# A change to a kernel

A Trainium2 kernel in raw Bass for eight cores. Each change is traced through the code before it is run; then its result is given, and at the end why.

## The reference

~~~python
import jax, jax.numpy as jnp
from jax import lax
import numpy as np
D_MODEL = 2048
BATCH = 4
SEQ = 2048
DEPTH = 1
CHUNK = 64
PLE_DIM = 256
EPS = 1e-6
MIX_A = D_MODEL // 2
CONV_GROUPS = 8
CONV_WIDTH = 3
MIX_B = D_MODEL // 2
GLA_HEADS = 4
GLA_DK_TOTAL = MIX_B // 2
GLA_DK = GLA_DK_TOTAL // GLA_HEADS
GLA_DV = MIX_B // GLA_HEADS
GLA_GATE_RANK = 16
GLA_TAU = 16.0
D_FF = ((8 * D_MODEL // 3 + 255) // 256) * 256
IN_SPLITS = (MIX_A, MIX_A, MIX_A,
             GLA_DK_TOTAL, GLA_DK_TOTAL, MIX_B, MIX_B, GLA_GATE_RANK,
             D_MODEL, D_MODEL)
IN_COLS = sum(IN_SPLITS)
kernel_name = "hybrid_shortconv_gla_gated_merge_block"
def rms_norm(x, gain):
    xf = x.astype(jnp.float32)
    y = xf * lax.rsqrt(jnp.mean(xf * xf, axis=-1, keepdims=True) + EPS)
    return (y * gain.astype(jnp.float32)).astype(x.dtype)
def short_conv_branch(u_x, u_b, u_c, conv_w, w_out):
    u = u_c * u_x
    y = lax.conv_general_dilated(
        u, conv_w[:, None, :].astype(u.dtype), window_strides=(1,),
        padding=[(CONV_WIDTH - 1, 0)],
        dimension_numbers=('NWC', 'WIO', 'NWC'),
        feature_group_count=MIX_A)
    return (u_b * y) @ w_out
def gla_branch(q, k, v, og, a_lr, w_alpha_up, b_alpha_up, head_gain, w_out):
    out_dtype = v.dtype
    bsz, seq = q.shape[0], q.shape[1]
    n = seq // CHUNK
    f32 = jnp.float32
    z = a_lr.astype(f32) @ w_alpha_up.astype(f32) + b_alpha_up.astype(f32)
    log_a = jax.nn.log_sigmoid(z) / GLA_TAU
    shp_k = (bsz, n, CHUNK, GLA_HEADS, GLA_DK)
    q = q.astype(f32).reshape(shp_k) * (GLA_DK ** -0.5)
    k = k.astype(f32).reshape(shp_k)
    v = v.astype(f32).reshape(bsz, n, CHUNK, GLA_HEADS, GLA_DV)
    b = jnp.cumsum(log_a.reshape(shp_k), axis=2)
    b_last = b[:, :, -1:]
    mid = b[:, :, CHUNK // 2:CHUNK // 2 + 1]
    a_fwd = jnp.einsum('bnthd,bnshd->bnhts', q * jnp.exp(b - mid), k * jnp.exp(mid - b))
    a_rev = jnp.einsum('bnthd,bnshd->bnhts', q * jnp.exp(mid - b), k * jnp.exp(b - mid))
    lower = jnp.tril(jnp.ones((CHUNK, CHUNK), dtype=bool))
    att = jnp.where(lower, a_fwd, a_rev)
    o_intra = jnp.einsum('bnhts,bnshv->bnthv', att, v)
    u_c = jnp.einsum('bnshd,bnshv->bnhdv', k * jnp.exp(b_last - b), v)
    decay = jnp.exp(b_last[:, :, 0])
    def step(state, inp):
        dec, upd = inp
        return dec[..., None] * state + upd, state
    s0 = jnp.zeros((bsz, GLA_HEADS, GLA_DK, GLA_DV), f32)
    _, s_in = lax.scan(step, s0, (jnp.moveaxis(decay, 1, 0), jnp.moveaxis(u_c, 1, 0)))
    s_in = jnp.moveaxis(s_in, 0, 1)
    o_inter = jnp.einsum('bnthd,bnhdv->bnthv', q * jnp.exp(b), s_in)
    o = (o_intra + o_inter).reshape(bsz, seq, GLA_HEADS, GLA_DV)
    o = o * lax.rsqrt(jnp.mean(o * o, axis=-1, keepdims=True) + EPS) * head_gain.astype(f32)
    o = o.reshape(bsz, seq, MIX_B) * jax.nn.silu(og.astype(f32))
    return o.astype(out_dtype) @ w_out
def setup_inputs(seed: int = 0) -> dict:
    key = jax.random.key(seed)
    ks = jax.random.split(key, 24)
    f32 = jnp.float32
    def nrm(k, shape, scale):
        return jax.random.normal(k, shape, f32) * scale
    def gain(k, dim):
        return 1.0 + 0.05 * jax.random.normal(k, (DEPTH, dim), f32)
    return {
        "x": nrm(ks[0], (BATCH, SEQ, D_MODEL), 1.0),
        "p": nrm(ks[1], (DEPTH, BATCH, SEQ, PLE_DIM), 1.0),
        "w_in": nrm(ks[2], (DEPTH, D_MODEL, IN_COLS), D_MODEL ** -0.5),
        "conv_w": nrm(ks[3], (DEPTH, CONV_WIDTH, MIX_A), CONV_WIDTH ** -0.5),
        "w_a_out": nrm(ks[4], (DEPTH, MIX_A, D_MODEL), MIX_A ** -0.5),
        "w_alpha_up": nrm(ks[5], (DEPTH, GLA_GATE_RANK, GLA_DK_TOTAL), GLA_GATE_RANK ** -0.5),
        "b_alpha_up": nrm(ks[6], (DEPTH, GLA_DK_TOTAL), 0.1),
        "gla_head_gain": gain(ks[7], GLA_DV),
        "w_b_out": nrm(ks[8], (DEPTH, MIX_B, D_MODEL), MIX_B ** -0.5),
        "w_mix_out": nrm(ks[9], (DEPTH, D_MODEL, D_MODEL), D_MODEL ** -0.5),
        "g_pre_mix": gain(ks[10], D_MODEL),
        "g_post_mix": gain(ks[11], D_MODEL),
        "g_pre_ffn": gain(ks[12], D_MODEL),
        "g_post_ffn": gain(ks[13], D_MODEL),
        "w_ff_gate": nrm(ks[14], (DEPTH, D_MODEL, D_FF), D_MODEL ** -0.5),
        "w_ff_up": nrm(ks[15], (DEPTH, D_MODEL, D_FF), D_MODEL ** -0.5),
        "w_ff_down": nrm(ks[16], (DEPTH, D_FF, D_MODEL), D_FF ** -0.5),
        "g_pre_ple": gain(ks[17], D_MODEL),
        "g_post_ple": gain(ks[18], D_MODEL),
        "w_ple_gate": nrm(ks[19], (DEPTH, D_MODEL, D_MODEL), D_MODEL ** -0.5),
        "w_ple_proj": nrm(ks[20], (DEPTH, PLE_DIM, D_MODEL), PLE_DIM ** -0.5),
    }
def reference(x, p, w_in, conv_w, w_a_out, w_alpha_up, b_alpha_up, gla_head_gain,
              w_b_out, w_mix_out, g_pre_mix, g_post_mix, g_pre_ffn, g_post_ffn,
              w_ff_gate, w_ff_up, w_ff_down, g_pre_ple, g_post_ple,
              w_ple_gate, w_ple_proj):
    split_idx = [int(c) for c in np.cumsum(IN_SPLITS)[:-1]]
    for i in range(DEPTH):
        h = rms_norm(x, g_pre_mix[i])
        proj = h @ w_in[i]
        (a_x, a_b, a_c, q, k, v, og, a_lr, gate_a, gate_b) = jnp.split(proj, split_idx, axis=-1)
        y_a = short_conv_branch(a_x, a_b, a_c, conv_w[i], w_a_out[i])
        y_b = gla_branch(q, k, v, og, a_lr, w_alpha_up[i], b_alpha_up[i],
                         gla_head_gain[i], w_b_out[i])
        mix = jax.nn.sigmoid(gate_a) * y_a + jax.nn.sigmoid(gate_b) * y_b
        x = x + rms_norm(mix @ w_mix_out[i], g_post_mix[i])
        h = rms_norm(x, g_pre_ffn[i])
        f = (jax.nn.silu(h @ w_ff_gate[i]) * (h @ w_ff_up[i])) @ w_ff_down[i]
        x = x + rms_norm(f, g_post_ffn[i])
        h = rms_norm(x, g_pre_ple[i])
        e = jax.nn.sigmoid(h @ w_ple_gate[i]) * (p[i] @ w_ple_proj[i])
        x = x + rms_norm(e, g_post_ple[i])
    return x
~~~

## The kernel

This version passes the check below. Parts that the changes do not touch are left out, as marked.

~~~python
import numpy as np
from contextlib import ExitStack
import ml_dtypes
import concourse.bass as bass
import concourse.mybir as mybir
from concourse.bass_utils import run_bass_kernel_spmd
F32 = mybir.dt.float32
BF16 = mybir.dt.bfloat16
AF = mybir.ActivationFunctionType
ALU = mybir.AluOpType
D = 2048
DFF = 5632
NTOK = 1024
# ... lines 14 to 17 left out
RING = 36864
# ... lines 19 to 24 left out
    def __init__(self, name, base=None):
        self.name = name
        self.w = {}
        self.r = {}
        self.base = dict(base) if base else {}
# ... lines 30 to 34 left out
class Eng:
    def __init__(self, name, sem):
        self.name = name
        self.sem = sem
        self.count = 0
        self.waited = {}
        self.prog = []
class Prog:
    def __init__(self, nc):
        self.nc = nc
        self.semcount = {}
        self.engs = {
            "pe": Eng("pe", "c_pe"),
            "act": Eng("act", "c_act"),
            "dve": Eng("dve", "c_dve"),
            "sp": Eng("sp", None),
            "pool": Eng("pool", None),
        }
        self.semnames = ["c_pe", "c_act", "c_dve"]
# ... lines 54 to 62 left out
    def _needs(self, E, reads, writes, partw):
# ... lines 64 to 74 left out
        for s, v in need.items():
            if E.name == "pe" and s == "c_pe":
                continue
            if E.waited.get(s, 0) < v:
                waits.append((s, v))
# ... lines 80 to 91 left out
    def emit(self, en, fn, reads=(), writes=(), partw=(), inc=True):
        E = self.engs[en]
        reads, writes, partw = self._flat(reads), self._flat(writes), self._flat(partw)
# ... lines 95 to 99 left out
        waits = self._needs(E, reads, writes, partw)
# ... lines 101 to 108 left out
        E.prog.append((waits, fn, incs))
        self._mark(ev, reads, writes, partw)
    def dma(self, en, sem, fn, reads=(), writes=(), partw=()):
        E = self.engs[en]
        if sem not in self.semcount:
            self.semcount[sem] = 0
            self.semnames.append(sem)
        reads, writes, partw = self._flat(reads), self._flat(writes), self._flat(partw)
        waits = self._needs(E, reads, writes, partw)
        self.semcount[sem] += 16
        ev = (sem, self.semcount[sem])
        E.prog.append((waits, fn, [(sem, 16)]))
        self._mark(ev, reads, writes, partw)
    def final_wait(self, en, sems):
        E = self.engs[en]
        waits = [(s, self.semcount[s]) for s in sems if self.semcount.get(s, 0) > 0]
        E.prog.append((waits, None, []))
    def replay(self):
        nc = self.nc
        with ExitStack() as st:
            H = {}
            for s in self.semnames:
                H[s] = st.enter_context(nc.semaphore(s))
# ... lines 132 to 147 left out
class Region:
    def __init__(self, lo, hi, ap, base):
        self.lo, self.hi, self.ap, self.base = lo, hi, ap, base
        self.bufs = []
    def buf(self, name):
        b = Buf(name, self.base)
        self.bufs.append(b)
        return b
class Mem:
    def __init__(self, nc, nbytes):
        self.t = nc.alloc_sbuf_tensor("arena", [128, nbytes // 4], F32)
        self.free = [(0, nbytes)]
        self.past = []
    def view(self, lo, nbytes, dt, pat=None, **kw):
        v = self.t[:, lo // 4:(lo + nbytes) // 4]
        if dt != F32:
            v = v.bitcast(dt)
        return v.rearrange(pat, **kw) if pat is not None else v
    def events(self, lo, hi):
        base = {}
        for a, b, bufs in self.past:
            if a < hi and lo < b:
                for x in bufs:
                    merge(base, x.all_events())
        return base
    def take(self, nbytes, dt=F32, pat=None, top=False, **kw):
        need = (nbytes + 63) // 64 * 64
        holes = sorted(self.free, reverse=top)
        for a, b in holes:
            if b - a >= need:
                lo = b - need if top else a
                self.free.remove((a, b))
                if lo > a:
                    self.free.append((a, lo))
                if lo + need < b:
# ... lines 183 to 188 stand in the diff
            self.free.append((r.lo, r.hi))
        merged = []
        for a, b in sorted(self.free):
            if merged and merged[-1][1] == a:
                merged[-1] = (merged[-1][0], b)
            else:
                merged.append((a, b))
        self.free = merged
def build_program():
    nc = bass.Bass("TRN2", target_bir_lowering=False)
    P = Prog(nc)
    def din(name, shape, dt=F32):
        return nc.dram_tensor(name, list(shape), dt, kind="ExternalInput").ap()
    x_d = din("x", [NTOK, D])
    xp_d = din("xp", [NTOK, D])
    p_d = din("p", [NTOK, 256])
# ... lines 205 to 211 left out
    w_mix = din("w_mix", [4, 128, 8192])
    w_ffu = din("w_ffu", [44, 128, 4096])
    w_fd = din("w_fd", [4, 128, 44 * 512])
    w_ple = din("w_ple", [4, 128, 9216])
    gcol_d = din("gcol", [128, 48])
    gpost_d = din("gpost", [3, D])
    convw_d = din("convw", [128, 24])
    waug_d = din("waug", [33, 512])
    hg_d = din("hg", [1, 256])
    ident_d = din("ident", [128, 128], BF16)
    mfr_d = din("mfr", [128, 256], BF16)
# ... lines 223 to 230 stand in the diff
        def __init__(self, which):
            self.which = which
            self.n = 0
        def next(self):
            i = self.which[self.n % len(self.which)]
            self.n += 1
            return banks[i], bankbufs[i]
    every = Banks(list(range(8)))
    dense = Banks([0, 1, 2, 3])
    little = Banks([4, 5, 6, 7])
# ... lines 241 to 252 stand in the diff
    hstat = const(8 * 4 * 4, F32, "p (a b) -> p a b", a=8)
    nbt = const(64, F32)
# ... lines 255 to 261 stand in the diff
    hstb = [Buf(f"hst{i}") for i in range(8)]
    nbb = [Buf(f"nb{h}") for h in range(4)]
    uhb = Buf("uh")
    hThb = Buf("hTh")
    ring = {"at": 0, "n": 0, "live": []}
    wsems = [Buf(f"wsem{j}") for j in range(6)]
    def wload(src):
        n = src.shape[-1]
        nbytes = (n * 2 + 63) // 64 * 64
        if ring["at"] + nbytes > RING:
            ring["at"] = 0
        lo, hi = ring["at"], ring["at"] + nbytes
# ... lines 274 to 281 left out
        buf = Buf("w", base)
        ring["live"] = kept + [(lo, hi, buf)]
        flat = M.view(ring_lo + lo, n * 2, BF16)
        j = ring["n"] % len(wsems)
        ring["n"] += 1
        P.dma("pool", f"w{j}", lambda e: e.dma_start(out=flat, in_=src, max_dma_last_dim=8192), writes=[buf, wsems[j]])
        return flat, buf
    def wfixed(region, name, src):
        b = region.buf(name)
        P.dma("pool", f"wf_{name}", lambda e: e.dma_start(out=region.ap, in_=src, max_dma_last_dim=8192), writes=[b])
        return b
    def k3(flat, k):
        return flat.rearrange("p (k c) -> p k c", k=k)
    def act(out, in_, func, reads, writes=(), partw=(), **kw):
        P.emit("act", lambda e: e.activation(out=out, in_=in_, func=func, **kw), reads=reads, writes=writes, partw=partw)
    def tt(out, in0, in1, op, reads, writes=(), partw=()):
        P.emit("dve", lambda e: e.tensor_tensor(out=out, in0=in0, in1=in1, op=op), reads=reads, writes=writes, partw=partw)
    def stt(out, in0, scalar, in1, op0, op1, reads, writes=(), partw=()):
        P.emit("dve", lambda e: e.scalar_tensor_tensor(out=out, in0=in0, scalar=scalar, in1=in1, op0=op0, op1=op1), reads=reads, writes=writes, partw=partw)
    def mm(out_ap, bb, pairs, reads, first=True, start=True, stop=True):
        n = len(pairs)
        for j, (l, r) in enumerate(pairs):
            P.emit("pe", lambda e, l=l, r=r, j=j: e.matmul(out_ap, lhsT=l, rhs=r, start=(start and j == 0), stop=(stop and j == n - 1)),
                   reads=reads if j == 0 else (), writes=[bb] if (j == 0 and first) else (),
                   partw=[bb] if (j == 0 and not first) else (), inc=(j == n - 1))
    def transposes(bk, bb, ins, reads):
        ptv = bk[:, :].bitcast(BF16)
        n = len(ins)
        for j, a in enumerate(ins):
            P.emit("pe", lambda e, j=j, a=a: e.transpose(out=ptv[:, j * 128:(j + 1) * 128], in_=a, identity=ident),
                   reads=list(reads) + [cb] if j == 0 else (), writes=[bb] if j == 0 else (), inc=(j == n - 1))
        return ptv
    def rstd_ops(st, sb, n):
        act(st[:, 1:2], st[:, 0:1], AF.Ln, [sb], [sb], scale=1.0 / n, bias=EPS)
        act(st[:, 2:3], st[:, 1:2], AF.Exp, [sb], [sb], scale=-0.5)
    for dst, src in [(ident, ident_d), (gcol, gcol_d.rearrange("p (a b) -> p a b", a=3)),
                     (mfr, mfr_d.rearrange("p (a b) -> p a b", a=2)),
                     (convw, convw_d.rearrange("p (a b) -> p a b", a=8)),
                     (waug[0:33, :], waug_d), (cmask, cm_d)]:
# ... lines 321 to 324 left out
    class Stage:
        def __init__(self, name, n, nbytes, dt):
            self.regs = [M.take(nbytes, dt) for _ in range(n)]
            self.bufs = [r.buf(f"{name}{j}") for j, r in enumerate(self.regs)]
            self.name = name
            self.n = 0
        def next(self):
            j = self.n % len(self.regs)
            self.n += 1
            return j, self.regs[j].ap, self.bufs[j]
        def drop(self):
            M.drop(*self.regs)
    def load_tile(stage, src, row, reads=()):
        j, ap, b = stage.next()
        P.dma("sp", f"ld_{stage.name}{j}", lambda e: e.dma_start(out=ap, in_=src[row:row + 128, :]), reads=reads, writes=[b])
        return ap, b
    def norm_stat(i, x, xbuf, xn, xnb):
        act(xn, x, AF.Square, [xbuf], [xnb, stb[i]], accum_out=stats[:, i, 0:1])
        rstd_ops(stats[:, i, :], stb[i], D)
    def norm_xn(i, x, xbuf, xn, xnb):
        P.emit("dve", lambda e: e.tensor_scalar(out=xn, in0=x, scalar1=stats[:, i, 2:3], scalar2=None, op0=ALU.mult),
               reads=[xbuf, stb[i]], writes=[xnb])
    def norm_tp(pool, xn, xnb):
        out = []
        for half in range(2):
            bk, bb = pool.next()
            ptv = transposes(bk, bb, [xn[:, (half * 8 + j) * 128:(half * 8 + j + 1) * 128] for j in range(8)], [xnb])
            out.append((ptv, bb, half))
        return out
    def norm_ev(tps, gi, hT, hTb):
# ... lines 355 to 366 stand in the diff
    augb = [aug_r.buf("aug0"), aug_r.buf("aug1")]
    kdp_r = M.take(8192, BF16, "p (i c) -> p i c", i=8)
    kdp = kdp_r.ap
    kdpb = [kdp_r.buf(f"kdp{i}") for i in range(8)]
    aug = aug_r.ap
    order = [4, 5, 6, 7, 0, 1, 2, 3]
    xin = {}
    def p_load(i):
        xin[i] = load_tile(xst, xp_d, i * 128)
# ... lines 376 to 405 left out
        bk, bb = dense.next()
# ... lines 407 to 409 left out
        bk, bb = pool.next()
        mm(bk[:, :], bb, [(waug[0:33, h * 128:(h + 1) * 128], aug[0:33, half * 512:(half + 1) * 512])], [augb[half], cb])
        act(sp, bk[:, :], AF.Exp, [bb], [spb], scale=-1.0)
        act(sp, sp, AF.Ln, [spb], [spb], bias=1.0)
# ... lines 414 to 420 left out
    def prefix_half(half, n0, between):
# ... lines 422 to 433 left out
        def flip(h):
            bk, bb = little.next()
            kdT = kdT_r[h % 2].ap
            ptv = transposes(bk, bb, [kdT[:, i * 128:(i + 1) * 128] for i in range(4)], [kdTb[h % 2]])
            act(kdp[:, half * 4:half * 4 + 4, h * 128:(h + 1) * 128], ptv[:, 0:512].rearrange("p (i t) -> p i t", i=4), AF.Copy,
                [bb], partw=kdpb[half * 4:half * 4 + 4])
# ... lines 440 to 466 left out
    def o_load(i):
        own[i] = [load_tile(xst, x_d, i * 128)]
    def o_prep(i):
        _, xn, xnb = xn_own.next()
        own[i] += [(xn, xnb)]
        norm_stat(i, *own[i][0], xn, xnb)
        norm_xn(i, *own[i][0], xn, xnb)
    for i in range(3):
# ... lines 475 to 481 stand in the diff
    GT = GT_r.ap
    GTb = GT_r.buf("GT")
    o_prep(0)
    for c in range(16):
        bk, bb = dense.next()
        mm(bk[:, :], bb, [(xnp[i].ap[:, c * 128:(c + 1) * 128], kdp[:, i, :]) for i in order],
           [[xnpb[i] for i in order], [kdpb[i] for i in order]])
        act(GT[:, c, :], bk[:, :], AF.Copy, [bb], partw=[GTb], scale=gcol[:, 0, c:c + 1])
        if c % 2 == 1:
# ... lines 491 to 493 left out
            norm_ev(norm_tp(little, *own[i][1]), 0, hT[:, :, i * 128:(i + 1) * 128], hTb[i])
            if i + 3 < 8:
                o_load(i + 3)
    M.drop(*xnp, kdp_r, *ep_r, *kdT_r)
    xn_own.drop()
    xst.drop()
    wq_r = M.take(16384, BF16)
    wqb = wfixed(wq_r, "wq", w_q)
    wq = k3(wq_r.ap, 16)
# ... lines 503 to 509 stand in the diff
    kdb = [[r.buf(f"kd{j}{h}") for h in range(2)] for j, r in enumerate(kd_r)]
    v_r = [M.take(4096, BF16, "p (i c) -> p i c", i=4) for _ in range(2)]
    vb = [[r.buf(f"v{j}{i}") for i in range(4)] for j, r in enumerate(v_r)]
    SO_r = [M.take(2048, F32) for _ in range(4)]
    SOb = [r.buf(f"so{j}") for j, r in enumerate(SO_r)]
    QK_r = [[M.take(1024, BF16) for _ in range(6)] for _ in range(3)]
    QKb = [[r.buf(f"qk{j}{n}") for n, r in enumerate(rs)] for j, rs in enumerate(QK_r)]
    E_r = [M.take(2048, F32) for _ in range(4)]
    Eb_ = [r.buf(f"E{j}") for j, r in enumerate(E_r)]
    kT_r = [M.take(1024, BF16) for _ in range(2)]
    kTb = [r.buf(f"kT{j}") for j, r in enumerate(kT_r)]
    sbf_r = [M.take(512, BF16) for _ in range(6)]
    sbfb = [r.buf(f"sbf{j}") for j, r in enumerate(sbf_r)]
    ubt_r = [M.take(1024, BF16) for _ in range(4)]
    ubtb = [r.buf(f"ubt{j}") for j, r in enumerate(ubt_r)]
    atm_r = [M.take(512, BF16, "p (a b) -> p a b", a=2) for _ in range(2)]
    atmb = [r.buf(f"atm{j}") for j, r in enumerate(atm_r)]
    atT_r = [M.take(256, BF16) for _ in range(2)]
    atTb = [r.buf(f"atT{j}") for j, r in enumerate(atT_r)]
    on_r = M.take(1024, F32)
    onb = on_r.buf("on")
    jk_r = M.take(512, BF16)
    jkb = jk_r.buf("jk")
# ... lines 533 to 546 left out
        act(F_, R_, AF.Exp, [Rb], [Fb], scale=-TAU)
        act(R_, R_, AF.Exp, [Rb], [Rb], scale=TAU)
        act(K_, K_, AF.Exp, [Kb], [Kb], scale=TAU)
        act(C, C, AF.Exp, [Cb], [Cb], scale=-TAU)
# ... lines 551 to 553 left out
        def __init__(self, n):
            self.pair, self.half = n // 2, n % 2
            self.j = n % 2
            self.sets = {}
            self.sb = {}
            self.ts = slice(self.half * 512, (self.half + 1) * 512)
            self.hb = hTb[self.half * 4:self.half * 4 + 4]
# ... lines 561 to 671 left out
    dec_r = [M.take(64, F32) for _ in range(4)]
# ... lines 673 to 675 left out
        pair, half = n // 2, n % 2
# ... lines 677 to 689 left out
    for n, stp in enumerate(steps):
        if stp.half == 0:
            flat, wb = wload(w_v[stp.pair])
            wvs[stp.pair] = [(k3(flat, 16), wb)]
            wv, wvb = wvs[stp.pair][0]
            flat, wb = wload(w_og[stp.pair])
# ... lines 696 to 704 left out
        if stp.half == 0:
            for h in (stp.pair * 2, stp.pair * 2 + 1):
                bk, bb = dense.next()
                c0 = (h % 2) * 256
                mm(bk[:, 0:256], bb, [(GT[:, c, h * 128:(h + 1) * 128], wv[:, c, c0:c0 + 256]) for c in range(16)], [GTb, wvb])
                act(S[:, h, :], bk[:, 0:256], AF.Copy, [bb], [Sb[h]])
        while pending:
# ... lines 712 to 718 stand in the diff
    uxb = [r.buf(f"ux{j}") for j, r in enumerate(ux_r)]
    u_r = [M.take(514 * 4, F32) for _ in range(2)]
    ub_ = [r.buf(f"u{j}") for j, r in enumerate(u_r)]
    y_r = [M.take(2048, F32) for _ in range(2)]
    yb = [r.buf(f"y{j}") for j, r in enumerate(y_r)]
    hal_r = M.take(64, F32)
    halb = hal_r.buf("hal")
    for cc in range(8):
        flat, wb = wload(w_conv[cc])
        wx, wbb, wc = [k3(flat[:, j * 2048:(j + 1) * 2048], 16) for j in range(3)]
        for half in range(2):
# ... lines 730 to 747 left out
            tt(u[:, 2:514], bkc[:, :], ux, ALU.mult, [bbc, uxb[q]], partw=[ub_[q]])
            run_small()
            bkb, bbb = dense.next()
            mm(bkb[:, :], bbb, [(wbb[:, k, :], hT[:, k, ts]) for k in range(16)], [wb, hb])
            P.emit("dve", lambda e, u=u, y=y, cc=cc: e.tensor_scalar(out=y, in0=u[:, 0:512], scalar1=convw[:, cc, 0:1], scalar2=None, op0=ALU.mult),
                   reads=[ub_[q], cb], writes=[yb[q]])
            for j in (1, 2):
                stt(y, u[:, j:j + 512], convw[:, cc, j:j + 1], y, ALU.mult, ALU.add, [ub_[q], cb, yb[q]], [yb[q]])
            tt(ua[:, cc, ts], bkb[:, :], y, ALU.mult, [bbb, yb[q]], partw=[uab])
# ... lines 757 to 765 stand in the diff
    sgab = [r.buf(f"sga{j}") for j, r in enumerate(sga_r)]
    sgc_r = [M.take(2048, F32) for _ in range(2)]
    sgcb = [r.buf(f"sgc{j}") for j, r in enumerate(sgc_r)]
    for dc in range(16):
        flat, wb = wload(w_gate[dc])
        wa = k3(flat[:, 0:1024], 8)
        wga = k3(flat[:, 1024:3072], 16)
        wbo = k3(flat[:, 3072:4096], 8)
        wgb = k3(flat[:, 4096:6144], 16)
        for half in range(2):
# ... lines 776 to 781 left out
            bgb, bbgb = every.next()
            mm(bgb[:, :], bbgb, [(wgb[:, k, :], hT[:, k, ts]) for k in range(16)], [wb, hb])
            act(sgc, bgb[:, :], AF.Sigmoid, [bbgb], [sgcb[half]])
            bya, bbya = every.next()
            mm(bya[:, :], bbya, [(wa[:, k, :], ua[:, k, ts]) for k in range(8)], [wb, uab])
            tt(sga, bya[:, :], sga, ALU.mult, [bbya, sgab[half]], [sgab[half]])
            byb, bbyb = every.next()
            mm(byb[:, :], bbyb, [(wbo[:, k, :], ubT[:, k, ts]) for k in range(8)], [wb, ubTb])
# ... lines 790 to 879 stand in the diff
        q = sg_n["n"] % 2
        sg_n["n"] += 1
# ... lines 882 to 915 stand in the diff
        mm(bk[:, :], bb, [(hid[part * 11 + k][:, i * 128:(i + 1) * 128], wv_[:, k, :]) for k in range(11)],
           [wb, hidb[part * 11][i // 4], hidb[part * 11 + 10][i // 4]], first=(part == 0), start=(part == 0), stop=(part == 3))
    def fd_load(cbk, part):
# ... lines 919 to 929 stand in the diff
            fd_load(cbk, part)
            for i in range(8):
# ... lines 932 to 988 stand in the diff
        bufs.append(wb)
    ple_part(0, 0, 10)
# ... lines 991 to 1056 stand in the diff
def make_consts():
    s = np.arange(128)[:, None]
    t = np.arange(128)[None, :]
    same = (s // 64) == (t // 64)
    mf = (same & (s <= t)).astype(np.float32)
    mr = (same & (s > t)).astype(np.float32)
    mfr = np.concatenate([mf, mr], axis=1).astype(ml_dtypes.bfloat16)
# ... lines 1064 to 1066 left out
def make_in_maps(inputs):
# ... lines 1068 to 1075 left out
    waug = np.zeros((33, 512), np.float32)
    waug[0:16] = f(inputs["w_alpha_up"])[0]
    waug[32] = f(inputs["b_alpha_up"])[0]
    hg = f(inputs["gla_head_gain"])[0].reshape(1, 256)
    ident, mfr, cm = make_consts()
# ... lines 1081 to 1085 left out
    one = lambda a: np.ascontiguousarray(a)
# ... lines 1087 to 1103 left out
        b, half = c // 2, c % 2
# ... lines 1105 to 1116 left out
        b, half = c // 2, c % 2
        out[b, half * NTOK:(half + 1) * NTOK] = np.asarray(res.results[c]["out"], dtype=np.float32)
    return out
~~~

## The check

Each version is built for the chip and then run in the instruction-level simulator with its race detector on. The run must end, and the outputs must be finite and agree with the reference within bounds. A version can fail by a data race, a semaphore race, a deadlock, NaN or inf, wrong values, a read of memory that it has not written, or a refusal by the build. The simulator fills memory that was never written with NaN and refuses most reads of bytes that still belong to an earlier tile. The race detector takes semaphore waits and drains, with what follows from them, as order. Queue order serves between TensorE's matmuls and transposes, except in the row-tile case below; on another engine it does not order a compute instruction's write after an earlier compute instruction's read, whatever the distance. It also counts as data races, when nothing orders them, two engines on one PSUM bank and 32-partition quadrant, reads included; two matmuls from different row tiles of one tiling mode into one bank and quadrant; and two Pool instructions in which different Q7 cores both read or both write the same 16 partitions, the cores being counted from each operand's start partition. A wait on an engine's compute instruction covers its earlier compute instructions. Most reads of SBUF or PSUM bytes last written under another tensor's name are refused, padding included.

## Change 1, to the kernel above

~~~diff
--- before.py
+++ after.py
@@ -183,6 +183,14 @@
                     self.free.append((lo + need, b))
                 return Region(lo, lo + need, self.view(lo, nbytes, dt, pat, **kw), self.events(lo, lo + need))
         raise AssertionError(f"no room for {nbytes}: {sorted(self.free)}")
+    def take_at(self, lo, nbytes, dt=F32, pat=None, **kw):
+        hi = lo + nbytes
+        for a, b in self.free:
+            if a <= lo and hi <= b:
+                self.free.remove((a, b))
+                self.free += [x for x in ((a, lo), (hi, b)) if x[0] < x[1]]
+                return Region(lo, hi, self.view(lo, nbytes, dt, pat, **kw), self.events(lo, hi))
+        raise AssertionError(f"{lo}:{hi} is not free: {sorted(self.free)}")
     def drop(self, *regions):
         for r in regions:
             self.past.append((r.lo, r.hi, r.bufs))
@@ -223,8 +231,7 @@
     cm_d = din("cm", [128, 512])
     out_d = nc.dram_tensor("out", [NTOK, D], F32, kind="ExternalOutput").ap()
     x1_d = nc.dram_tensor("x1s", [NTOK, D], F32, kind="Internal").ap()
-    x2_d = nc.dram_tensor("x2s", [NTOK, D], F32, kind="Internal").ap()
-    M = Mem(nc, 206 * 1024)
+    M = Mem(nc, 212800)
     banks = [nc.alloc_psum_tensor(f"bank{i}", [128, 512], F32) for i in range(8)]
     bankbufs = [Buf(f"bank{i}") for i in range(8)]
     class Banks:
@@ -241,12 +248,8 @@
     def const(nbytes, dt=F32, pat=None, **kw):
         return M.take(nbytes, dt, pat, **kw).ap
     ident = const(256, BF16)
-    mfr = const(512, BF16, "p (a b) -> p a b", a=2)
     gcol = const(192, F32, "p (a b) -> p a b", a=3)
     convw = const(96, F32, "p (a b) -> p a b", a=8)
-    hgb = const(1024, F32)
-    waug = const(2048, F32)
-    cmask = const(2048, F32)
     ones = const(64, F32)
     stats = const(8 * 4 * 4, F32, "p (a b) -> p a b", a=8)
     ssqp = const(8 * 4 * 4, F32, "p (a b) -> p a b", a=8)
@@ -255,7 +258,11 @@
     uh = const(64, F32)
     hTh = const(16 * 2 * 2, BF16, "p (k t) -> p k t", k=16)
     ring_lo = M.take(RING).lo
-    cb = Buf("consts")
+    B0 = ring_lo + RING
+    gla_r = M.take(1024 + 2048 + 2048 + 512)
+    hgb, waug, cmask = [M.view(gla_r.lo + a, b, F32) for a, b in ((0, 1024), (1024, 2048), (3072, 2048))]
+    mfr = M.view(gla_r.lo + 5120, 512, BF16, "p (a b) -> p a b", a=2)
+    cb = gla_r.buf("consts")
     onesb = Buf("ones")
     stb = [Buf(f"st{i}") for i in range(8)]
     ssqpb = [Buf(f"ssqp{i}") for i in range(8)]
@@ -355,12 +362,12 @@
         for ptv, bb, half in tps:
             tt(hT[:, half * 8:(half + 1) * 8, :], ptv.rearrange("p (k t) -> p k t", k=8),
                gcol[:, gi, half * 8:(half + 1) * 8].unsqueeze(2).to_broadcast([128, 8, 128]), ALU.mult, [bb, cb], partw=[hTb])
+    hTp_r = M.take_at(B0 + 49152, 32768, BF16, "p (k t) -> p k t", k=16)
     xst = Stage("xst", 3, 8192, F32)
     wk_r = M.take(16384, BF16)
     wal_r = M.take(512, BF16)
     xnp = [M.take(4096, BF16) for _ in range(8)]
     xnpb = [r.buf(f"xnp{i}") for i, r in enumerate(xnp)]
-    hTp_r = M.take(32768, BF16, "p (k t) -> p k t", k=16)
     hTp = hTp_r.ap
     hTpb = [hTp_r.buf(f"hTp{i}") for i in range(8)]
     aug_r = M.take(4096, F32)
@@ -475,7 +482,7 @@
         o_load(i)
     prefix_half(0, 0, lambda h: None)
     M.drop(hTp_r)
-    hT_r = M.take(32768, BF16, "p (k t) -> p k t", k=16, top=True)
+    hT_r = M.take_at(hTp_r.lo, 32768, BF16, "p (k t) -> p k t", k=16)
     hT = hT_r.ap
     hTb = [hT_r.buf(f"hT{i}") for i in range(8)]
     GT_r = M.take(16384, BF16, "p (c d) -> p c d", c=16)
@@ -503,7 +510,7 @@
     S_r = M.take(4096, F32, "p (h v) -> p h v", h=4)
     S = S_r.ap
     Sb = [S_r.buf(f"S{h}") for h in range(4)]
-    ubT_r = M.take(16384, BF16, "p (k t) -> p k t", k=8)
+    ubT_r = M.take_at(B0 + 122880, 16384, BF16, "p (k t) -> p k t", k=8)
     ubT = ubT_r.ap
     ubTb = ubT_r.buf("ubT")
     kd_r = [M.take(2048, BF16, "p (i c) -> p i c", i=4) for _ in range(2)]
@@ -712,7 +719,7 @@
             run_small()
         pending = stp.small()
     M.drop(wk_r, wal_r, wq_r, GT_r, aug_r)
-    ua_r = M.take(16384, BF16, "p (k t) -> p k t", k=8)
+    ua_r = M.take_at(B0 + 5632, 16384, BF16, "p (k t) -> p k t", k=8)
     ua = ua_r.ap
     uab = ua_r.buf("ua")
     ux_r = [M.take(2048, F32) for _ in range(2)]
@@ -757,9 +764,9 @@
             run_small()
     while pending:
         run_small()
-    M.drop(S_r, *kd_r, *v_r, *SO_r, *[r for rs in QK_r for r in rs], *E_r, *kT_r, *sbf_r, *ubt_r, *atm_r, *atT_r, on_r, jk_r, *dec_r)
+    M.drop(gla_r, S_r, *kd_r, *v_r, *SO_r, *[r for rs in QK_r for r in rs], *E_r, *kT_r, *sbf_r, *ubt_r, *atm_r, *atT_r, on_r, jk_r, *dec_r)
     M.drop(*ux_r, *u_r, *y_r, hal_r)
-    mix_r = M.take(32768, BF16, "p (k t) -> p k t", k=16)
+    mix_r = M.take_at(B0 + 90112, 32768, BF16, "p (k t) -> p k t", k=16)
     mixT = mix_r.ap
     mixb = [mix_r.buf("mix0"), mix_r.buf("mix1")]
     sga_r = [M.take(2048, F32) for _ in range(2)]
@@ -790,90 +797,112 @@
             tt(sgc, byb[:, :], sgc, ALU.mult, [bbyb, sgcb[half]], [sgcb[half]])
             tt(mixT[:, dc, ts], sga, sgc, ALU.add, [sgab[half], sgcb[half]], partw=[mixb[half]])
     M.drop(hT_r, ua_r, ubT_r, *sga_r, *sgc_r)
-    def load_gb(j):
-        r = M.take(8192, F32)
-        b = r.buf("gb")
-        P.dma("sp", "ldg", lambda e: e.dma_start(out=r.ap, in_=gpost_d[j].partition_broadcast(128)), writes=[b])
-        return r, b
+    def at(lo, nbytes, dt=F32, pat=None, **kw):
+        return M.take_at(B0 + lo, nbytes, dt, pat, **kw)
+    def tile_at(lo, name):
+        r = at(lo, 4096, BF16, "p (k t) -> p k t", k=16)
+        return r, r.buf(name)
+    pT_r = at(147456, 4096, BF16, "p (k t) -> p k t", k=2)
+    pT = pT_r.ap
+    pTb = pT_r.buf("pT")
+    jk_r = at(159744, 1024, BF16)
+    jkb = jk_r.buf("jk")
+    jk = jk_r.ap
+    gbs_r = [at(139264 + 2048 * j, 2048) for j in range(4)]
+    gbs_b = [r.buf(f"gbs{j}") for j, r in enumerate(gbs_r)]
+    def gain(j, cbk):
+        ap, b = gbs_r[cbk].ap, gbs_b[cbk]
+        P.dma("sp", f"ldg{cbk}", lambda e: e.dma_start(out=ap, in_=gpost_d[j, cbk * 512:(cbk + 1) * 512].partition_broadcast(128)), writes=[b])
     x1b = [Buf(f"x1d{i}") for i in range(8)]
-    x2b = [Buf(f"x2d{i}") for i in range(8)]
     class Post:
-        def __init__(self, m, mb, xtile, spill, spillb, gi, hTn, hTnb, xn_stage, gb, gbb, jk, jkb_, pool=every):
-            self.pool = pool
-            self.m, self.mb, self.xtile, self.spill, self.spillb = m, mb, xtile, spill, spillb
-            self.gi, self.hTn, self.hTnb, self.xn_stage = gi, hTn, hTnb, xn_stage
-            self.gb, self.gbb, self.jk, self.jkb = gb, gbb, jk, jkb_
-            self.xn = {}
-        def evict(self, bk, bb, i, cbk):
-            cs = slice(cbk * 512, (cbk + 1) * 512)
-            act(self.jk, bk[:, :], AF.Square, [bb], [self.jkb], [ssqpb[i]], accum_out=ssqp[:, i, cbk:cbk + 1])
-            tt(self.m[i][:, cs], bk[:, :], self.gb[:, cs], ALU.mult, [bb, self.gbb], partw=[self.mb[i]])
-        def rstd(self, i):
-            st = stats[:, i, :]
-            P.emit("dve", lambda e: e.reduce_sum(out=st[:, 0:1], in_=ssqp[:, i, :], axis=mybir.AxisListType.X), reads=[ssqpb[i]], writes=[stb[i]])
-            rstd_ops(st, stb[i], D)
-        def add(self, i):
-            x, xb_ = self.xtile(i)
-            m = self.m[i]
-            stt(m, m, stats[:, i, 2:3], x, ALU.mult, ALU.add, [xb_, stb[i]], [self.mb[i]])
-            P.dma("sp", f"spill{i}", lambda e: e.dma_start(out=self.spill[i * 128:(i + 1) * 128, :], in_=m), reads=[self.mb[i]], writes=[self.spillb[i]])
-            _, xn, xnb = self.xn_stage.next()
-            self.xn[i] = (xn, xnb)
-            norm_stat(i, m, self.mb[i], xn, xnb)
-        def scale(self, i):
-            norm_xn(i, self.m[i], self.mb[i], *self.xn[i])
-        def flip(self, i):
-            norm_ev(norm_tp(self.pool, *self.xn[i]), self.gi, self.hTn[i], self.hTnb[i])
-    def last_step(post, j):
-        if j < 8:
-            post.rstd(j)
-        if 1 <= j <= 8:
-            post.scale(j - 1)
-        if j < 8:
-            post.add(j)
-        if 2 <= j <= 9:
-            post.flip(j - 2)
-    m_r = [M.take(8192, F32) for _ in range(8)]
+        def __init__(self, parts, whole, spill, gi, hTn, hTnb, xn, xnb, pool, after_add):
+            self.parts, self.whole, self.spill = parts, whole, spill
+            self.gi, self.hTn, self.hTnb, self.xn, self.xnb = gi, hTn, hTnb, xn, xnb
+            self.pool, self.after_add = pool, after_add
+        def one(self, j):
+            st = stats[:, j, :] if j < 8 else None
+            if j < 8:
+                P.emit("dve", lambda e: e.reduce_sum(out=st[:, 0:1], in_=ssqp[:, j, :], axis=mybir.AxisListType.X), reads=[ssqpb[j]], writes=[stb[j]])
+                rstd_ops(st, stb[j], D)
+                r2 = st[:, 2:3]
+                for out, m, x, rds, wr in self.parts(j):
+                    stt(out, m, r2, x, ALU.mult, ALU.add, [stb[j]] + rds, wr)
+                if self.spill is not None:
+                    t, tb = self.whole(j)
+                    P.dma("sp", f"spill{j}", lambda e: e.dma_start(out=self.spill[j * 128:(j + 1) * 128, :], in_=t), reads=[tb], writes=[x1b[j]])
+                self.after_add(j)
+            if 1 <= j <= 8:
+                i = j - 1
+                t, tb = self.whole(i)
+                xn, xnb = self.xn[i % 2], self.xnb[i % 2]
+                norm_stat(i, t, tb, xn, xnb)
+                act(xn, t, AF.Copy, [tb, stb[i]], [xnb], scale=stats[:, i, 2:3])
+        def two(self, j):
+            if 2 <= j <= 9:
+                i = j - 2
+                norm_ev(norm_tp(self.pool, self.xn[i % 2], self.xnb[i % 2]), self.gi, self.hTn[i], self.hTnb[i])
+    def paced(post, at1, at2):
+        todo = {}
+        for j in range(10):
+            if j in at1:
+                todo.setdefault(at1[j], []).append(lambda j=j: post.one(j))
+            if j in at2:
+                todo.setdefault(at2[j], []).append(lambda j=j: post.two(j))
+        return todo
+    m_r = [at(8192 + 8192 * i, 8192) for i in range(8)]
     mb = [r.buf(f"m{i}") for i, r in enumerate(m_r)]
-    xst = Stage("xs1", 3, 8192, F32)
-    xn_s = Stage("xn1", 3, 4096, BF16)
-    gb_r, gbb = load_gb(0)
-    jk_r = M.take(1024, BF16)
-    jkb = jk_r.buf("jk1")
+    xs_r = [at(lo, 8192) for lo in (73728, 81920, 122880)]
+    xs_b = [r.buf(f"xs{j}") for j, r in enumerate(xs_r)]
+    xn_r = [at(131072 + 4096 * j, 4096, BF16) for j in range(2)]
+    xn_b = [r.buf(f"xnm{j}") for j, r in enumerate(xn_r)]
     mt_rd = [Buf(f"mixrd{i}") for i in range(8)]
     hT2 = mixT
     hT2b = [Buf(f"hT2{i}") for i in range(8)]
-    xres = {}
+    def load_res(i):
+        if i < 8:
+            P.dma("sp", f"ld_xs{i % 3}", lambda e: e.dma_start(out=xs_r[i % 3].ap, in_=x_d[i * 128:(i + 1) * 128, :]), writes=[xs_b[i % 3]])
     for i in range(3):
-        xres[i] = load_tile(xst, x_d, i * 128)
-    def x_of(i):
-        return xres[i]
-    post = Post([r.ap for r in m_r], mb, x_of, x1_d, x1b, 1, [hT2[:, :, i * 128:(i + 1) * 128] for i in range(8)], hT2b, xn_s, gb_r.ap, gbb, jk_r.ap, jkb)
+        load_res(i)
     for cbk in range(4):
-        flat, wb = wload(w_mix[cbk])
-        wv_ = k3(flat, 16)
-        for i in range(8):
+        gain(0, cbk)
+    post = Post(lambda j: [(m_r[j].ap, m_r[j].ap, xs_r[j % 3].ap, [xs_b[j % 3]], [mb[j]])], lambda j: (m_r[j].ap, mb[j]), x1_d,
+                1, [hT2[:, :, i * 128:(i + 1) * 128] for i in range(8)], hT2b, [r.ap for r in xn_r], xn_b, every, lambda j: load_res(j + 3))
+    todo = paced(post, {j: 2 * j for j in range(9)}, {j: 2 * j + 1 for j in range(2, 10)})
+    n_blk = {"n": 0}
+    def step():
+        for f in todo.pop(n_blk["n"], ()):
+            f()
+        n_blk["n"] += 1
+    ring["at"] = 16384
+    mixw = {}
+    for cbk, tiles in ((0, range(8)), (1, range(8)), (2, range(4)), (3, range(4)), (2, range(4, 8)), (3, range(4, 8))):
+        if cbk not in mixw:
+            flat, wb = wload(w_mix[cbk])
+            mixw[cbk] = (k3(flat, 16), wb)
+        wv_, wb = mixw[cbk]
+        cs = slice(cbk * 512, (cbk + 1) * 512)
+        for i in tiles:
             bk, bb = every.next()
             mm(bk[:, :], bb, [(mixT[:, k, i * 128:(i + 1) * 128], wv_[:, k, :]) for k in range(16)], [wb, mixb[i // 4], mt_rd[i]])
-            post.evict(bk, bb, i, cbk)
+            act(jk, bk[:, :], AF.Square, [bb], [jkb], [ssqpb[i]], accum_out=ssqp[:, i, cbk:cbk + 1])
+            tt(m_r[i].ap[:, cs], bk[:, :], gbs_r[cbk].ap, ALU.mult, [bb, gbs_b[cbk]], partw=[mb[i]])
             if cbk == 3:
                 hT2b[i].base = mt_rd[i].all_events()
-                last_step(post, i)
-                if i + 3 < 8:
-                    xres[i + 3] = load_tile(xst, x_d, (i + 3) * 128)
+            if cbk == 3 or (cbk == 2 and i >= 4):
+                step()
     hid_r, hid, hidb = [], [], []
-    def take_hid(n):
-        r = M.take(n * 2048, BF16, "p (k t) -> p k t", k=n)
+    def take_hid(lo, n):
+        r = at(lo, n * 2048, BF16, "p (k t) -> p k t", k=n)
         bs = [r.buf(f"hid{len(hid_r)}{s}") for s in range(2)]
         hid_r.append(r)
         for k in range(n):
             hid.append(r.ap[:, k, :])
             hidb.append(bs)
-    take_hid(4)
-    sg_r = [M.take(2048, F32) for _ in range(2)]
+    take_hid(0, 4)
+    sg_r = [at(151552 + 2048 * j, 2048) for j in range(2)]
     sgb2 = [r.buf(f"sgf{j}") for j, r in enumerate(sg_r)]
     sg_n = {"n": 0}
-    def ff_up(w, wb, fc, half):
+    def ff_up(w, wb, fc, half, between=None):
         wg, wu = k3(w[:, 0:2048], 16), k3(w[:, 2048:4096], 16)
         ts = slice(half * 512, (half + 1) * 512)
         hb = hT2b[half * 4:half * 4 + 4]
@@ -882,34 +911,55 @@
         bg, bbg = every.next()
         mm(bg[:, :], bbg, [(wg[:, k, :], hT2[:, k, ts]) for k in range(16)], [wb, hb])
         act(sg_r[q].ap, bg[:, :], AF.Silu, [bbg], [sgb2[q]])
+        if between is not None:
+            between()
         bu, bbu = every.next()
         mm(bu[:, :], bbu, [(wu[:, k, :], hT2[:, k, ts]) for k in range(16)], [wb, hb])
         tt(hid[fc][:, ts], bu[:, :], sg_r[q].ap, ALU.mult, [bbu, sgb2[q]], partw=[hidb[fc][half]])
+        if between is not None:
+            between()
     first = []
-    last_step(post, 8)
     for fc in range(4):
         first.append(wload(w_ffu[fc]))
-        ff_up(*first[fc], fc, 0)
-        if fc == 0:
-            last_step(post, 9)
+        ff_up(*first[fc], fc, 0, step)
+    for n in sorted(todo):
+        for f in todo[n]:
+            f()
     for fc in range(4):
         ff_up(*first[fc], fc, 1)
-    M.drop(*m_r, gb_r, jk_r)
-    xst.drop()
-    xn_s.drop()
-    for n in (7, 11, 11, 11):
-        take_hid(n)
+    M.drop(*m_r, *xs_r, *xn_r)
+    for lo, n in ((8192, 7), (22528, 11), (45056, 11), (67584, 11)):
+        take_hid(lo, n)
+    pst = [at(131072 + 1024 * j, 1024) for j in range(2)]
+    pstb = [r.buf(f"pst{j}") for j, r in enumerate(pst)]
+    pbf = [at(133120 + 512 * j, 512, BF16) for j in range(2)]
+    pbfb = [r.buf(f"pbf{j}") for j, r in enumerate(pbf)]
+    def embed(i):
+        j = i % 2
+        P.dma("sp", f"ldp{j}", lambda e: e.dma_start(out=pst[j].ap, in_=p_d[i * 128:(i + 1) * 128, :]), writes=[pstb[j]])
+        P.emit("dve", lambda e: e.tensor_copy(out=pbf[j].ap, in_=pst[j].ap), reads=[pstb[j]], writes=[pbfb[j]])
+    def embed_flip(i):
+        j = i % 2
+        bk, bb = every.next()
+        ptv = transposes(bk, bb, [pbf[j].ap[:, 0:128], pbf[j].ap[:, 128:256]], [pbfb[j]])
+        act(pT[:, :, i * 128:(i + 1) * 128], ptv[:, 0:256].rearrange("p (k t) -> p k t", k=2), AF.Copy, [bb], partw=[pTb])
     for fc in range(4, 44):
         w, wb = wload(w_ffu[fc])
         for half in range(2):
             ff_up(w, wb, fc, half)
+        if 8 <= fc < 16:
+            embed(fc - 8)
+        if 9 <= fc < 17:
+            embed_flip(fc - 9)
     mix_r.bufs += hT2b + mt_rd
-    M.drop(mix_r, *sg_r)
-    m_r = [M.take(8192, F32) for _ in range(8)]
+    M.drop(mix_r, *sg_r, *pst, *pbf)
+    m_r = [at(90112 + 6144 * i, 6144) for i in range(8)]
     mb = [r.buf(f"mf{i}") for i, r in enumerate(m_r)]
-    gb_r, gbb = load_gb(1)
-    jk_r = M.take(1024, BF16)
-    jkb = jk_r.buf("jk2")
+    tl_r = [at(151552 + 2048 * j, 2048) for j in range(4)]
+    tl = [r.ap for r in tl_r] + [m_r[j].ap[:, 1024:1536] for j in range(4)]
+    tlb = [r.buf(f"tl{j}") for j, r in enumerate(tl_r)] + [mb[j] for j in range(4)]
+    for cbk in range(4):
+        gain(1, cbk)
     fdw = {}
     def down(cbk, part, i, bk, bb):
         wv_, wb = fdw[(cbk, part)]
@@ -919,11 +969,14 @@
         flat, wb = wload(w_fd[cbk][:, part * 5632:(part + 1) * 5632])
         fdw[(cbk, part)] = (k3(flat, 11), wb)
     def evict(i, cbk, bk, bb):
-        cs = slice(cbk * 512, (cbk + 1) * 512)
-        act(jk_r.ap, bk[:, :], AF.Square, [bb], [jkb], [ssqpb[i]], accum_out=ssqp[:, i, cbk:cbk + 1])
-        tt(m_r[i].ap[:, cs], bk[:, :], gb_r.ap[:, cs], ALU.mult, [bb, gbb], partw=[mb[i]])
+        act(jk, bk[:, :], AF.Square, [bb], [jkb], [ssqpb[i]], accum_out=ssqp[:, i, cbk:cbk + 1])
+        if cbk < 3:
+            tt(m_r[i].ap[:, cbk * 512:(cbk + 1) * 512], bk[:, :], gbs_r[cbk].ap, ALU.mult, [bb, gbs_b[cbk]], partw=[mb[i]])
+        else:
+            tt(tl[i], bk[:, :], gbs_r[cbk].ap, ALU.mult, [bb, gbs_b[cbk]], [tlb[i]])
     while every.n % 8:
         every.next()
+    ring["at"] = 0
     for cbk in range(3):
         bks = [every.next() for _ in range(8)]
         for part in range(4):
@@ -932,57 +985,64 @@
                 down(cbk, part, i, *bks[i])
                 if part == 3:
                     evict(i, cbk, *bks[i])
+        gain(2, cbk)
     bks = [every.next() for _ in range(8)]
     first4, last4 = range(4), range(4, 8)
-    hT3, hT3b = {}, {}
-    def take_hT3(i):
-        r = M.take(4096, BF16, "p (k t) -> p k t", k=16)
-        hT3[i], hT3b[i] = r.ap, r.buf(f"hT3{i}")
+    hT3, hT3b, hT3r = {}, {}, {}
+    X_r, X, Xb = {}, {}, {}
+    def take_X(i, lo):
+        X_r[i] = at(lo, 8192)
+        X[i], Xb[i] = X_r[i].ap, X_r[i].buf(f"X{i}")
+        P.dma("sp", f"ldX{i}", lambda e: e.dma_start(out=X[i], in_=x1_d[i * 128:(i + 1) * 128, :]), reads=[x1b[i]], writes=[Xb[i]])
+    def take_hT3(i, lo):
+        hT3r[i], hT3b[i] = tile_at(lo, f"hT3{i}")
+        hT3[i] = hT3r[i].ap
+    take_X(0, 160768)
+    take_hT3(4, 168960)
+    post = None
+    def after_add(j):
+        if j == 3:
+            M.drop(tl_r[2], tl_r[3])
+            take_hT3(5, 155648)
     for part, tiles in ((0, first4), (0, last4), (1, first4), (2, first4), (1, last4), (3, first4), (2, last4), (3, last4)):
         if tiles is first4:
             fd_load(3, part)
-        if (part, tiles) == (3, first4):
-            M.drop(hid_r[2])
-            for i in first4:
-                take_hT3(i)
-            xst = Stage("xs2", 2, 8192, F32)
-            xn_s = Stage("xn2", 3, 4096, BF16)
-            for i in range(2):
-                xres[i] = load_tile(xst, x1_d, i * 128, reads=[x1b[i]])
-            post = Post([r.ap for r in m_r], mb, x_of, x2_d, x2b, 2, hT3, hT3b, xn_s, gb_r.ap, gbb, jk_r.ap, jkb, pool=Banks([0, 1, 2, 3]))
-        if (part, tiles) == (3, last4):
-            M.drop(hid_r[3])
-            for i in last4:
-                take_hT3(i)
         for i in tiles:
             down(3, part, i, *bks[i])
             if part == 3:
                 evict(i, 3, *bks[i])
-                last_step(post, i)
-                if i + 2 < 8:
-                    xres[i + 2] = load_tile(xst, x1_d, (i + 2) * 128, reads=[x1b[i + 2]])
+            if post is not None:
+                step()
         if (part, tiles) == (0, last4):
             M.drop(*hid_r[0:2])
+            take_X(1, 0)
+            take_X(2, 8192)
+            take_hT3(0, 16384)
+        if (part, tiles) == (1, last4):
+            M.drop(hid_r[2])
+            take_X(3, 20480)
+            xn_r = [at(28672 + 4096 * j, 4096, BF16) for j in range(2)]
+            xn_b = [r.buf(f"xnf{j}") for j, r in enumerate(xn_r)]
+            take_hT3(1, 36864)
+            take_hT3(6, 40960)
+            post = Post(lambda j: [(X[j][:, 0:1536], m_r[j].ap, X[j][:, 0:1536], [mb[j]], [Xb[j]]),
+                                   (X[j][:, 1536:2048], tl[j], X[j][:, 1536:2048], [tlb[j]], [Xb[j]])],
+                        lambda j: (X[j], Xb[j]), None, 2, hT3, hT3b, [r.ap for r in xn_r], xn_b, Banks([0, 1, 2, 3]), after_add)
+            todo = paced(post, {0: 0, 1: 3, 2: 6, 3: 9, 4: 11, 5: 13, 6: 15, 7: 17, 8: 19}, {2: 7, 3: 10, 4: 12, 5: 13, 6: 15, 7: 17, 8: 19, 9: 20})
+            n_blk["n"] = 0
+        if (part, tiles) == (2, last4):
+            M.drop(hid_r[3])
+            take_X(4, 45056)
+            take_X(5, 53248)
+            take_hT3(2, 61440)
     M.drop(hid_r[4])
-    pT_r = M.take(4096, BF16, "p (k t) -> p k t", k=2)
-    pT = pT_r.ap
-    pTb = pT_r.buf("pT")
-    pst = Stage("pst", 2, 1024, F32)
-    pbf = Stage("pbf", 2, 512, BF16)
-    for i in range(8):
-        pf, pfb = load_tile(pst, p_d, i * 128)
-        _, pb, pbb = pbf.next()
-        P.emit("dve", lambda e, o=pb, a=pf: e.tensor_copy(out=o, in_=a), reads=[pfb], writes=[pbb])
-        bk, bb = every.next()
-        ptv = transposes(bk, bb, [pb[:, 0:128], pb[:, 128:256]], [pbb])
-        act(pT[:, :, i * 128:(i + 1) * 128], ptv[:, 0:256].rearrange("p (k t) -> p k t", k=2), AF.Copy, [bb], partw=[pTb])
+    take_X(6, 65536)
+    take_X(7, 73728)
+    take_hT3(3, 81920)
+    take_hT3(7, 86016)
     ple = {}
-    def ple_part(s, c0, c1, region=None):
-        src = w_ple[s][:, c0 * 512:c1 * 512]
-        if region is None:
-            flat, wb = wload(src)
-        else:
-            flat, wb = region.ap, wfixed(region, f"ple{s}", src)
+    def ple_part(s, c0, c1):
+        flat, wb = wload(w_ple[s][:, c0 * 512:c1 * 512])
         w = k3(flat, c1 - c0)
         cols, bufs = ple.setdefault(s, ([], []))
         cols += [w[:, k, :] for k in range(c1 - c0)]
@@ -991,66 +1051,69 @@
     ple_part(0, 10, 18)
     ple_part(1, 0, 7)
     ple_part(1, 7, 18)
-    sgd_r = [M.take(2048, F32, top=True) for _ in range(2)]
-    sgdb = [r.buf(f"sgd{j}") for j, r in enumerate(sgd_r)]
-    gb3_r, gb3b = load_gb(2)
-    jk3_r = M.take(1024, BF16, top=True)
-    jk3b = jk3_r.buf("jk3")
-    e_r, eb = {}, {}
+    gain(2, 3)
     n_e = {"n": 0}
-    def ple_block(i, s):
+    late = {}
+    def ple_mm(i, s):
         cols, wb = ple[s]
         wg, wp = cols[:16], cols[16:]
         ts = slice(i * 128, (i + 1) * 128)
-        cs = slice(s * 512, (s + 1) * 512)
-        q = n_e["n"] % 2
-        n_e["n"] += 1
-        sg, sb_ = sgd_r[q].ap, sgdb[q]
         bp, bbp = every.next()
         mm(bp[:, :], bbp, [(pT[:, k, ts], wp[k]) for k in range(2)], [wb, pTb])
         bg, bbg = every.next()
         mm(bg[:, :], bbg, [(hT3[i][:, k, :], wg[k]) for k in range(16)], [wb, hT3b[i]])
-        act(sg, bg[:, :], AF.Sigmoid, [bbg], [sb_])
+        return bp, bbp, bg, bbg
+    def gate(sg, sb_, bg, bbg, table):
+        if table:
+            act(sg, bg[:, :], AF.Sigmoid, [bbg], [sb_])
+        else:
+            act(sg, bg[:, :], AF.Exp, [bbg], [sb_], scale=-1.0)
+            act(sg, sg, AF.Ln, [sb_], [sb_], bias=1.0)
+            act(sg, sg, AF.Exp, [sb_], [sb_], scale=-1.0)
+    def ple_block(i, s, table):
+        bp, bbp, bg, bbg = ple_mm(i, s)
+        q = n_e["n"] % 2
+        n_e["n"] += 1
+        sg, sb_ = tl[q], tlb[q]
+        gate(sg, sb_, bg, bbg, table)
         tt(sg, bp[:, :], sg, ALU.mult, [bbp, sb_], [sb_])
-        act(jk3_r.ap, sg, AF.Square, [sb_], [jk3b], [ssqpb[i]], accum_out=ssqp[:, i, s:s + 1])
-        tt(e_r[i].ap[:, cs], sg, gb3_r.ap[:, cs], ALU.mult, [sb_, gb3b], partw=[eb[i]])
-    def finish(i):
+        act(jk, sg, AF.Square, [sb_], [jkb], [ssqpb[i]], accum_out=ssqp[:, i, s:s + 1])
+        tt(m_r[i].ap[:, s * 512:(s + 1) * 512], sg, gbs_r[s].ap, ALU.mult, [sb_, gbs_b[s]], partw=[mb[i]])
+    def rstd_of(i):
         st = stats[:, i, :]
         P.emit("dve", lambda e: e.reduce_sum(out=st[:, 0:1], in_=ssqp[:, i, :], axis=mybir.AxisListType.X), reads=[ssqpb[i]], writes=[stb[i]])
         rstd_ops(st, stb[i], D)
-        x, xb_ = xres[i]
-        e_ = e_r[i].ap
-        stt(e_, e_, st[:, 2:3], x, ALU.mult, ALU.add, [xb_, stb[i]], [eb[i]])
-        P.dma("sp", f"stx{i}", lambda e: e.dma_start(out=out_d[i * 128:(i + 1) * 128, :], in_=e_), reads=[eb[i]])
+    def finish(i):
+        r = stats[:, i, 2:3]
+        sg, sb_ = late[i]
+        stt(X[i][:, 0:1536], m_r[i].ap, r, X[i][:, 0:1536], ALU.mult, ALU.add, [mb[i], stb[i]], [Xb[i]])
+        stt(X[i][:, 1536:2048], sg, r, X[i][:, 1536:2048], ALU.mult, ALU.add, [sb_, stb[i]], [Xb[i]])
+        P.dma("sp", f"stx{i}", lambda e: e.dma_start(out=out_d[i * 128:(i + 1) * 128, :], in_=X[i]), reads=[Xb[i]])
+    for s, tiles in ((0, first4), (1, first4), (0, last4), (1, last4)):
+        for i in tiles:
+            ple_block(i, s, False)
+            step()
+    assert not todo, todo
+    ple_part(2, 0, 18)
     for i in range(8):
-        last_step(post, 8 + i)
-        if i == 1:
-            M.drop(gb_r, jk_r)
-        e_r[i] = M.take(8192, F32)
-        eb[i] = e_r[i].buf(f"e{i}")
-        ple_block(i, 0)
-        if i >= 1:
-            M.drop(m_r[i - 1])
-    M.drop(m_r[7])
-    xst.drop()
-    xn_s.drop()
-    pst.drop()
-    pbf.drop()
-    r2 = M.take(18432, BF16)
-    xst = Stage("xs3", 3, 8192, F32)
-    ple_part(2, 0, 18, r2)
+        ple_block(i, 2, True)
+    ple_part(3, 0, 18)
     for i in range(8):
-        ple_block(i, 1)
-    ple_part(3, 0, 18)
-    for i in range(3):
-        xres[i] = load_tile(xst, x2_d, i * 128, reads=[x2b[i]])
-    for i in range(8):
-        ple_block(i, 2)
-    for i in range(8):
-        ple_block(i, 3)
-        finish(i)
-        if i + 3 < 8:
-            xres[i + 3] = load_tile(xst, x2_d, (i + 3) * 128, reads=[x2b[i + 3]])
+        bp, bbp, bg, bbg = ple_mm(i, 3)
+        q = n_e["n"] % 2
+        n_e["n"] += 1
+        sg, sb_ = tl[q], tlb[q]
+        late[i] = (sg, sb_)
+        gate(sg, sb_, bg, bbg, False)
+        if i > 0:
+            rstd_of(i - 1)
+        tt(sg, bp[:, :], sg, ALU.mult, [bbp, sb_], [sb_])
+        act(jk, sg, AF.Square, [sb_], [jkb], [ssqpb[i]], accum_out=ssqp[:, i, 3:4])
+        tt(sg, sg, gbs_r[3].ap, ALU.mult, [sb_, gbs_b[3]], [sb_])
+        if i > 0:
+            finish(i - 1)
+    rstd_of(7)
+    finish(7)
     P.final_wait("sp", [f"stx{i}" for i in range(8)])
     P.replay()
     return nc
~~~

### Trace

1. The hunks in order.
- `take_at` claims a fixed byte range and inherits `events` of past regions.
- `x2_d` goes; the arena becomes 212800 bytes.
- `mfr`, `hgb`, `waug` and `cmask` move into `gla_r`, and `cb` becomes its buffer.
- `hTp`, `hT`, `ubT`, `ua` and `mix` get fixed offsets from `B0`; `gla_r` is dropped after the last `run_small`.
- `load_gb` becomes four `gbs` tiles with semaphores `ldg0..3`. `Post` becomes `one`/`two`, with `paced` and `step`.
- The mix loop is reordered with `ring["at"] = 16384`.
- `hid` gets fixed places, and the embedding of `p` moves into the ff loop.
- `m_r` shrinks to 6144 bytes plus `tl`. X tiles reload `x1_d`, and the result is built in X.
- The ple blocks are paced, with an Exp/Ln/Exp gate.

2. Space. The constants are 256+192+128+64+128+128+128+64+64+64 = 1216, so B0 = 1216+36864 = 38080 and 174720 bytes follow. The highest fixed tile is `take_hT3(4, 168960)`, ending at 173056. The whole arena, 212800, is below about 208 KiB. `gla_r` holds 1024+2048+2048+512 = 5632, matching the views at 0, 1024, 3072 and 5120. This closes.

3. Early places. `xst` is at 5632..30208, `wk` at 30208..46592, `wal` to 47104, `hTp` at 49152..81920, `xnp` at 81920..114688, `aug` to 118784 and `kdp` to 126976. The sizes of `ep_r`, `kdT_r` and `xn_own` are in left-out lines, so the place of GT against `ubT` at 122880 cannot be formed. `wq` lands at 5632..22016, which is where `ua` goes after `M.drop(wk_r, wal_r, wq_r, GT_r, aug_r)`. `mix` at 90112..122880 follows the drops of QK, E and aug. No conflict appears in the printed lines.

4. Ring. `w_mix` pieces take 16384 bytes: cbk 0 at 16384, cbk 1 at 0, cbk 2 at 16384, cbk 3 at 0. Pieces 2 and 3 are live together without overlap. The first four `w_ffu` loads go to 16384, 24576, 0 and 8192, all disjoint. `w_fd` uses slots 0, 11264 and 22528; part 3 of cbk 3 reuses slot 0 after part 0's last use. The ple pieces sit at 11264..21504, 21504..29696, 29696..36864 and 0..11264. Piece 2 is at 11264..29696, piece 3 at 0..18432, each loaded after its predecessor's blocks. The ring's overlap bookkeeping is left out.

5. Mix pacing. Steps 0..3 run in (3, 0-3), 4..7 in (2, 4-7), 8..11 in (3, 4-7), and 12..19 in the four `ff_up` calls of half 0. `one(4)` at step 8 follows the eviction of tile 4. `two(5)` at step 11 writes hT2 tile 3 before the first `ff_up` reads tiles 0..3. For xn, `one(1)` at 2 fills slot 0, `two(2)` at 5 reads it and `one(3)` at 6 refills it; the last are `one(8)` at 16 and `two(9)` at 19. This closes.

6. Are the closures in `one` safe, given that `P.dma` only stores `fn` (`E.prog.append((waits, fn, [(sem, 16)]))`) and `replay` comes at the end? `mm` guards itself with `l=l, r=r, j=j`. In `one(j)` the spill is `lambda e: e.dma_start(out=self.spill[j * 128:(j + 1) * 128, :], in_=t)` after `t, tb = self.whole(j)`. Later in the same call, for `1 <= j <= 8`, stands `i = j - 1` and `t, tb = self.whole(i)`. The lambda holds the variable, not its value.
- j = 0: no rebinding, so the DMA reads m_r[0].
- j = 1: at replay `t` is m_r[0], so rows 128..255 of `x1_d` receive tile 0.
- j = 4: rows 512..639 receive tile 3.
- j = 7: rows 896..1023 receive tile 6.
The bookkeeping, `reads=[tb]`, was evaluated at emission and still names mb[j].

7. First consequence, values. `take_X(i, ...)` loads block i of `x1_d` as the residual, so tiles 1..7 get the previous tile's x1. The data is finite and the results are wrong.

8. Second consequence, order. Spill j reads m_r[j-1], but its read event is recorded on mb[j]. The read after write is covered: the wait on DVE's stt j also covers stt j-1. Is a later overwrite of m_r[j-1] covered? m_r[1] is at 16384..24576 and m_r[2] at 24576..32768. After `M.drop(*m_r, *xs_r, *xn_r)`, `hid_r[1]` is taken at 8192..22528. Its spill events come from m_r[0] and m_r[1] only, giving semaphores `spill0` and `spill1`.
The DMA counted by `spill2` really reads m_r[1]. hid chunk fc = 8 lies at 8192+4*2048 = 16384..18432 and is written by DVE in `tt(hid[fc][:, ts], ...)`. That write waits for spill0 and spill1, not for spill2.

9. Does another wait order spill2 before fc = 8? `spill2` appears on mb[2] and x1b[2]. m_r[2] overlaps `hid_r[2]` (22528..45056), first written at fc = 11. x1b[2] is waited for by `ldX2`, later still. `load_res` and `embed` wait on none of the spills. Completion of another DMA on the sp queue proves nothing, since the Trainium skill's DMA page says completion is not FIFO per issuing engine. Chunks 8, 9 and 10 therefore overwrite bytes of m_r[1] with no order against the DMA's read.
The same holds for spill5: it reads m_r[4] at 40960..49152, and `hid_r[2]` writes 40960..45056 with, of the spills, only spill1..4 in its base.

10. Down phase. Steps 0..3 are (3, first4), 4..7 (2, last4), 8..11 (3, last4), 12..27 ple. `tl[4..7]` alias columns 1024..1536 of m_r[0..3]; their evictions at 8, 9, 10 and 11 follow `one(0..3)` at 0, 3, 6 and 9. hT3(5) takes the bytes of `tl_r[2]` and `tl_r[3]` after `one(3)`'s stt. The xn slots alternate properly: at 13, `one(5)` fills slot 0 after `two(4)` at 12. Tile 3's ple block at 15 follows `two(5)` at 13. The post pool uses banks 0..3 while tiles 4..7 accumulate in 4..7. All of this closes.

11. Tail. The gate gives exp(-ln(1+exp(-x))), the sigmoid. m_r columns for s = 0 of tiles 4..7 are written from step 20, after `one(7)` at 17. `late` alternates tl[0] and tl[1], and `finish(i - 1)` is emitted before reuse. This closes.

12. Weighing. One rebinding of `t` causes both faults. The unordered pair of the spill2 DMA read and the DVE write of hid chunk 8 exists on every schedule, as no wait links them, and the detector meets it in the run well before the output comparison. Wrong residual tiles would be the second failure. The forecast is a data race on SBUF bytes of m_r[1].

Verdict before the run: it fails with a data race (chance of passing: 3 in 100).

### Result

The version gave wrong values.

~~~text
output 0 (4, 2048, 2048): relative error 9.572e-01 (under 2e-2 is asked for); farthest at (3, 1202, 258): 4.777390956878662 for -7.929801940917969
~~~

## Trying a fix

Steps 6 and 7 found it. Batch 3, row 1202 is local row 1202 - 1024 = 178, in tile 1, the first wrong one; 9.572e-01 fits seven of eight wrong residuals. The spill must keep its own `t`; binding it in the lambda suffices. No other printed closure slips.

~~~diff
--- before.py
+++ after.py
@@ -830,5 +830,5 @@
                 if self.spill is not None:
                     t, tb = self.whole(j)
-                    P.dma("sp", f"spill{j}", lambda e: e.dma_start(out=self.spill[j * 128:(j + 1) * 128, :], in_=t), reads=[tb], writes=[x1b[j]])
+                    P.dma("sp", f"spill{j}", lambda e, t=t: e.dma_start(out=self.spill[j * 128:(j + 1) * 128, :], in_=t), reads=[tb], writes=[x1b[j]])
                 self.after_add(j)
             if 1 <= j <= 8:
~~~

The default argument keeps tile j when `replay` calls the lambda, so block j of `x1_d` holds tile j, and the DMA reads exactly the bytes that `mb[j]` records. Space, counts and waits stay the same. The aliases of `tl` onto `m_r` and the paced steps hold in the printed code. The remaining risk is a second wrong value hidden by the large residual error, or one resting on left-out lines; it weighs little. Chance of passing: 93 in 100.

The patched version passed the check.

The pass confirms that binding `t` was enough and that the residual error hid no second failure; the patched version was not run on a chip. The patch cures the fault, adds no wait and gives up nothing of the change. The one hunk was the only edit, so the run tested it alone, and no other printed place needs mending.

## Why change 1 failed

The deciding rule is Python's own: a closure looks a variable up when it is called, not when it is made, and here the call waits until `P.replay()`. Before the change, the spill in `add` captured `m`, which that call assigned once, and `norm_stat` and `norm_xn` ran on arguments. The instructions themselves name the wrong source, so a chip would store the wrong tiles too.

The trace in hindsight. Steps 6 and 7 found the cause. Step 9 misjudged the race by closing on "Completion of another DMA on the sp queue proves nothing". Spill2's read is what matters there, and within one queue of one DMA engine a later packet's write comes after an earlier packet's read. A wait for that later DMA can therefore order an earlier DMA's read.

`load_res(5)` follows spill2 on sp, and the `stt` of tile 5 waits for it before DVE writes chunk 8. For spill5, whose tile is reached at chunk 20, the `embed` loads waited for by `tensor_copy` serve. Likely this is why no race was reported; the message does not say. Nothing orders packets across engines, but by the Trainium skill's DMA page these 128-row copies should each use all 16 engines, so the reads of spill2 and spill5 would be over in time.

Step 12's "exists on every schedule, as no wait links them" was thus unsupported, and the certain value fault belonged first. The patched version does not depend on this order: spill j reads `m_r[j]`, which its event is recorded on.

To carry over. When instruction closures are replayed later, check each captured name for a second assignment in the same call; and before calling an earlier DMA's read unordered, look for a later DMA on the same queue that the overwriting engine already waits for and that writes on every DMA engine the read uses.
